# A change to a kernel

A Trainium2 kernel in Tile. Each change is traced through the code before it is run; then its result is given, and at the end why.

## The inputs

From the reference program:

~~~python
D_MODEL = 1024
BATCH = 1
SEQ = 512
DEPTH = 2
DEC_BATCH = 1
DEC_SEQ = 64
PAST_LEN = 256
CHUNK = 64
N_META = 16
D_RNN = D_MODEL
N_RNN_BLOCKS = 8
RNN_BLOCK = D_RNN // N_RNN_BLOCKS
CONV_W = 4
LRU_C = 8.0
N_HEADS = 8
HEAD_DIM = D_MODEL // (2 * N_HEADS)
V_DIM = 2 * HEAD_DIM
QK_W = N_HEADS * 2 * HEAD_DIM
D_ATT = N_HEADS * V_DIM
IN_COLS = 2 * D_RNN + 2 * QK_W + 2 * D_ATT + 2 * D_MODEL
Q_BLOCK = 128
ROPE_THETA = 10000.0
EPS = 1e-6
kernel_name = "hawk_diffattn_gated_stream_step"
F32 = jnp.float32
_drawn_inputs = setup_inputs
def setup_inputs(seed: int = 0) -> dict:
    key = jax.random.key(seed)
    ks = jax.random.split(key, 32)
    def nrm(k, shape, scale):
        return jax.random.normal(k, shape, F32) * scale
    u = jax.random.uniform(ks[12], (DEPTH, D_RNN), F32, 0.9, 0.999)
    return {
        "x_prompt": nrm(ks[0], (BATCH, SEQ, D_MODEL), 1.0),
        "x_sample": nrm(ks[1], (DEC_BATCH, DEC_SEQ, D_MODEL), 1.0),
        "cache_k": nrm(ks[2], (DEPTH, DEC_BATCH, PAST_LEN, N_HEADS, 2, HEAD_DIM), 1.0),
        "cache_v": nrm(ks[3], (DEPTH, DEC_BATCH, PAST_LEN, N_HEADS, V_DIM), 1.0),
        "state_conv": nrm(ks[4], (DEPTH, DEC_BATCH, CONV_W - 1, D_RNN), 1.0),
        "state_rnn": nrm(ks[5], (DEPTH, DEC_BATCH, D_RNN), 0.5),
        "meta_tokens": nrm(ks[6], (N_META, D_MODEL), 1.0),
        "norm_w": 1.0 + nrm(ks[7], (DEPTH, D_MODEL), 0.01),
        "w_in": nrm(ks[8], (DEPTH, D_MODEL, IN_COLS), D_MODEL ** -0.5),
        "conv_w": nrm(ks[9], (DEPTH, CONV_W, D_RNN), CONV_W ** -0.5),
        "conv_b": nrm(ks[10], (DEPTH, D_RNN), 0.01),
        "w_rg": nrm(ks[11], (DEPTH, N_RNN_BLOCKS, RNN_BLOCK, RNN_BLOCK), RNN_BLOCK ** -0.5),
        "b_rg": nrm(ks[13], (DEPTH, D_RNN), 0.01),
        "w_ig": nrm(ks[14], (DEPTH, N_RNN_BLOCKS, RNN_BLOCK, RNN_BLOCK), RNN_BLOCK ** -0.5),
        "b_ig": nrm(ks[15], (DEPTH, D_RNN), 0.01),
        "lru_lambda": jnp.log(u) - jnp.log1p(-u),
        "lambda_q1": nrm(ks[16], (DEPTH, HEAD_DIM), 0.1),
        "lambda_k1": nrm(ks[17], (DEPTH, HEAD_DIM), 0.1),
        "lambda_q2": nrm(ks[18], (DEPTH, HEAD_DIM), 0.1),
        "lambda_k2": nrm(ks[19], (DEPTH, HEAD_DIM), 0.1),
        "subln_w": 1.0 + nrm(ks[20], (DEPTH, V_DIM), 0.01),
        "w_proj_rnn": nrm(ks[21], (DEPTH, D_RNN, D_MODEL), D_RNN ** -0.5),
        "w_proj_att": nrm(ks[22], (DEPTH, D_ATT, D_MODEL), D_ATT ** -0.5),
        "w_out": nrm(ks[23], (DEPTH, D_MODEL, D_MODEL), D_MODEL ** -0.5),
        "final_norm_w": 1.0 + nrm(ks[24], (D_MODEL,), 0.01),
    }
def setup_inputs(seed=0):
    import zlib
    import numpy as np
    out = dict(_drawn_inputs(seed))
    spreads = {}
    factors = {'norm_w': 4.846,
     'b_rg': 8.0,
     'b_ig': 8.0,
     'lambda_q2': 2.682,
     'lambda_k2': 8.0,
     'subln_w': 8.0,
     'final_norm_w': 32.409,
     'cache_k': 8.0,
     'cache_v': 8.0,
     'conv_b': 4.622}
    for name, (base, spread) in spreads.items():
        noise = np.random.default_rng([zlib.crc32(name.encode()), seed]).standard_normal(out[name].shape)
        drawn = base * np.exp(spread * noise) if base else spread * noise
        out[name] = __import__('jax').numpy.asarray(drawn.astype(out[name].dtype))
    for name, factor in factors.items():
        out[name] = (out[name] * factor).astype(out[name].dtype)
    return out
~~~

## The kernel

This version passes the check below. Parts that the changes do not touch are left out, as marked.

~~~python
import math
from contextlib import ExitStack
import numpy as np
import concourse.bass as bass
import concourse.tile as tile
from concourse import mybir
from concourse._compat import with_exitstack
import concourse._compat as _compat
def _warn_once_fixed(msg, *args, **kwargs):
    kwargs.pop("level", None)
    pass
_compat.warn_once_per_call_stack = _warn_once_fixed
_compat.log.warn_once_per_call_stack = _warn_once_fixed
try:
    import concourse.bass as _b
    _b.log.warn_once_per_call_stack = _warn_once_fixed
except Exception:
    pass
FT = mybir.dt.float32
FR = mybir.dt.float32r
BF = mybir.dt.bfloat16
I32 = mybir.dt.int32
AF = mybir.ActivationFunctionType
OP = mybir.AluOpType
AX = mybir.AxisListType
D = 1024
DEPTH = 2
NS, NM, NF = 64, 16, 512
T = NS + NM + NF
PAST = 256
NH = 8
KT = 8
EPS = 1e-6
XR, ZR, QO, KO, VO, ZA, GR, GA = [i * 1024 for i in range(8)]
TW = 596
ARENA = 52
MASKED = -3.0e38
def f32(ap):
    return ap.bitcast(FT)
def type_segments(l, c0, n):
    bounds = ((0, 64, "S"), (64, 80, "M"), (80, T, "F")) if l == 0 else ((0, 16, "M"), (16, 80, "S"), (80, T, "F"))
    out = []
    for a, b, t in bounds:
        lo, hi = max(a, c0), min(b, c0 + n)
        if lo < hi:
            out.append((lo, hi - lo, t, lo - a))
    return out
CANON = {"S": 0, "M": 64, "F": 80}
def canon_segments(l, c0, n):
    if l == 0:
        return [(c0, n, c0)]
    return [(a, m, CANON[t] + i) for a, m, t, i in type_segments(l, c0, n)]
@with_exitstack
def tile_kernel(ctx, tc, I, O):
    nc = tc.nc
    V, S, P, PE, SY = nc.vector, nc.scalar, nc.gpsimd, nc.tensor, nc.sync
    ctx.enter_context(tc.manual_schedule())
    def pool(name, **kw):
        return tc.tile_pool(name=name, bufs=1, reuse_waits="tile", **kw)
# ... lines 60 to 63 left out
    dr = ctx.enter_context(tc.tile_pool(name="dr", bufs=1, space=bass.MemoryType.DRAM))
    ps = ctx.enter_context(pool("ps", space=bass.MemoryType.PSUM))
    def blk(name, dt=FT, w=T):
        return ar.tile([128, w], dt, name=name, tag="blk", bufs=ARENA)
    def ps_d():
        return ps.tile([128, 512], FT, name="pd", bufs=2)
    def ps_t():
        return ps.tile([128, 512], FT, name="pt", bufs=3)
    def ps_s():
        return ps.tile([128, 2, 512], FT, name="pss")
    def ps_o():
        return ps.tile([128, 512], FT, name="po")
    def small(name, n, dt=FT, bufs=2):
        return sm.tile([128, n], dt, name=name, bufs=bufs)
    seq, index = [], {}
    def add(key, *loads):
        index[key] = len(seq)
        seq.append(loads)
    def col(w, c):
        return w[:, c:c + 128].rearrange("(k p) c -> p k c", p=128)
    def order_rnn():
        return ["ga0", "ga1", "ga2", "ga3", "ga4", "ga5", "xr0", "zr0", "ga6", "xr1", "zr1", "ga7", "xr2", "zr2", "pa0",
                "xr3", "zr3", "pa1", "xr4", "zr4", "xr5", "zr5", "pa2", "xr6", "zr6", "xr7", "zr7", "pa3", "pa4",
                "pa5", "pa6", "pa7"]
    for l in range(DEPTH):
        win = I["w_in"][l]
        for h in range(NH):
            add((l, f"A{h}"), col(win, QO + 128 * h), col(win, KO + 128 * h))
            add((l, f"B{h}"))
            add((l, f"V{h}"), col(win, VO + 128 * h))
            add((l, f"Z{h}"), col(win, ZA + 128 * h))
        for nm in order_rnn():
            c = 128 * int(nm[2:])
            add((l, nm), col(I["w_proj_att"][l], c) if nm[:2] == "pa" else col(win, {"ga": GA, "xr": XR, "zr": ZR}[nm[:2]] + c))
        for j in range(KT):
            add((l, f"gr{j}"), col(win, GR + 128 * j))
# ... lines 100 to 106 left out
    def wdma(n):
        if n < len(seq):
            stg[n] = []
            for src in seq[n]:
                t = wp.tile([128, KT, 128], FT, name="stg", bufs=4)
                SY.dma_start(t, src)
                stg[n].append(t)
    def wparts(piece):
        n, q = divmod(piece, 2)
# ... lines 116 to 123 left out
        else:
            k = slice(4 * q, 4 * q + 4)
            yield stg[n][0][:, k], wt[n][0][:, k], wt[n][1][:, k]
    def whi(piece):
        n, q = divmod(piece, 2)
        if n < len(seq):
            if q == 0:
                wt[n] = [wp.tile([128, KT, 128], FR, name=x, bufs=3) for x in ("wh", "wl")]
            for src, hi, lo in wparts(piece):
                S.activation(hi, src, AF.Copy)
    def wlo(piece, E=V):
        if piece < 2 * len(seq):
            for src, hi, lo in wparts(piece):
                E.tensor_tensor(lo, src, f32(hi), op=OP.subtract)
    deferred = []
    def later(f):
        deferred.append(f)
    def flush():
        fs = deferred[:]
        deferred.clear()
        for f in fs:
            f()
    active = []
    def step():
        for g in list(active):
            try:
                next(g)
            except StopIteration:
                active.remove(g)
    upto = {}
    def ahead(f, last):
        for i in range(upto[f], last + 1):
            f(i)
        upto[f] = max(upto[f], last + 1)
    def dense(key, xs, evac, cols, hook=None, banks=(ps_d, ps_d)):
        n = index[key]
        single = len(cols) == 1
        ahead(wdma, n + 3 + single)
        wh, wl = wt[n]
        xh, xl = xs
        for hf, (c0, m) in enumerate(cols):
            p = banks[hf]()
            i = 0
            for k in range(KT):
                for a, b in ((wh, xh), (wh, xl), (wl, xh)):
                    PE.matmul(p[:, :m], a[:, k], b[k][:, c0:c0 + m], start=(i == 0), stop=(i == 23))
                    i += 1
            flush()
            if hook:
                hook(hf)
            evac(hf, c0, m, p)
            step()
            if single:
                ahead(whi, 2 * n + 5)
            ahead(wlo, 2 * n + (5 if single else hf + 3))
            ahead(whi, 2 * n + (6 if single else hf + 4))
        del wt[n]
    ALL = [(0, 296), (296, 296)]
    def live(l):
        return ALL if l == 0 else [(16, 288), (304, 288)]
    ident = cn.tile([128, 128], FT, name="ident")
    S.dma_start(ident, I["ident"])
    prm_in = blk("prm_in", w=256).rearrange("p (a b) -> p a b", a=2)
    def prow(c, r0, src, n, q=SY):
        q.dma_start(prm_in[r0:r0 + n, c, :], src)
    prow(0, 0, I["norm_w"].rearrange("l (j p) -> (l j) p", p=128), 16, S)
# ... lines 190 to 200 left out
    rc = cn.tile([128, T], FT, name="rc")
    rs = cn.tile([128, T], FT, name="rs")
    rb = cn.tile([128, T], FT, name="rb")
    def load_rope(l, q):
        for k, t in enumerate((rc, rs)):
            for c, n, src in canon_segments(l, 0, T):
                q.dma_start(t[:, c:c + n], I["rope"][k][:, src:src + n])
# ... lines 208 to 211 left out
    for i, nm in enumerate(("lambda_q1", "lambda_k1", "lambda_q2", "lambda_k2")):
# ... lines 213 to 223 left out
    ones = cn.tile([128, 128], FT, name="ones")
    V.memset(ones, 1.0)
    MAGIC = 0x5F3759DF
# ... lines 227 to 232 left out
        for _ in range(3):
# ... lines 234 to 241 left out
    TILES = [(80 + 128 * i, 128) for i in range(4)] + [(0, 80)]
    def rstd(ss, n=5, E=V):
        v = small("v5", 5)[:, :n]
        E.tensor_scalar(v, ss, 1.0 / D, EPS, op0=OP.mult, op1=OP.add)
        return rsqrt(v, n, E)
# ... lines 247 to 262 left out
    def set_rb(y, E=V):
        for t, (c, n) in enumerate(TILES):
            dg = sm.tile([128, 128], FT, name="dg", bufs=3)
            E.tensor_scalar(dg[:n, :n], ident[:n, :n], y[:n, t:t + 1], None, op0=OP.mult)
            p = ps_t()
            PE.matmul(p[:, :n], ones[:n, :], dg[:n, :n], start=True, stop=True)
            S.activation(rb[:, c:c + n], p[:, :n], AF.Copy)
        V.tensor_tensor(rc, rc, rb, op=OP.mult)
        V.tensor_tensor(rs, rs, rb, op=OP.mult)
    hsp = [dr.tile([KT, 128, T], FT, name=f"hsp{l}") for l in range(DEPTH)]
    prm = cn.tile([128, 2, 128], FT, name="prm")
    nw = cn.tile([128, 16], FT, name="nw")
    hb = cn.tile([128, 32], FT, name="hb")
    spc = cn.tile([128, 2, 16], FT, name="spc")
    lm = cn.tile([128, 8], FT, name="lm")
    msk = cn.tile([2, 416], BF, name="msk")
    def norm_w(l, j): return nw[:, 8 * l + j:8 * l + j + 1]
    def conv_w(l, k, j): return prm[:, 0, 16 + 32 * l + 8 * k + j:16 + 32 * l + 8 * k + j + 1]
    def conv_b(l, j): return prm[:, 0, 80 + 8 * l + j:80 + 8 * l + j + 1]
    def state_rnn(l, j): return prm[:, 1, 16 + 8 * l + j:16 + 8 * l + j + 1]
    def state_conv(l, k, j): return prm[:, 1, 32 + 24 * l + 8 * k + j:32 + 24 * l + 8 * k + j + 1]
    def half_brg(l, j): return hb[:, 8 * l + j:8 * l + j + 1]
    def half_big(l, j): return hb[:, 16 + 8 * l + j:16 + 8 * l + j + 1]
    def sp_m4(l, j): return spc[:, 0, 8 * l + j:8 * l + j + 1]
    def sp_p2(l, j): return spc[:, 1, 8 * l + j:8 * l + j + 1]
    def neg_lam(l): return lm[:, 4 + l:5 + l]
    def sub_w(l): return lm[:, 6 + l:7 + l]
    lam_init = [0.8 - 0.6 * math.exp(-0.3 * l) for l in range(DEPTH)]
    def parameter_steps():
        for _ in range(6):
# ... lines 293 to 312 left out
        for _ in range(8):
# ... lines 314 to 331 left out
        V.tensor_scalar(hb, prm[:, 0, 96:128], 0.5, None, op0=OP.mult)
    def split(x, c0=0, name="s"):
        hi, lo = blk(name + "h", FR), blk(name + "l", FR)
        S.activation(hi[:, c0:], x[:, c0:], AF.Copy)
        later(lambda: V.tensor_tensor(lo[:, c0:], x[:, c0:], f32(hi[:, c0:]), op=OP.subtract))
        return hi, lo
# ... lines 338 to 340 left out
    ss0 = cn.tile([128, 2, 5], FT, name="ss0")
# ... lines 342 to 348 left out
    def products(k, n):
        for u, hf, p in units:
            if u == n:
                c0, m = ALL[hf]
                for i, (a, b) in enumerate(((0, hwh), (0, hwl), (1, hwh))):
                    PE.matmul(p[:, :m], wt[n][a][:, k], b[k][:, c0:c0 + m], start=(k == 0 and i == 0),
                              stop=(k == KT - 1 and i == 2))
    def squares(g):
        for t, (c, n) in enumerate(TILES):
            if t < 3:
                S.activation(junk[0][:n], xt[t][g][:n], AF.Square, accum_out=ss0[:n, g, t:t + 1])
            else:
                V.scalar_tensor_tensor(junk[1][:n], xt[t][g][:n], 1.0, xt[t][g][:n], op0=OP.mult, op1=OP.mult,
                                       accum_out=ss0[:n, g, t:t + 1])
    def rows_to_channels(k):
        g, kk = divmod(k, 4)
        ks = slice(128 * kk, 128 * kk + 128)
        pa = ps_t()
        for t in range(4):
            PE.transpose(pa[:, 128 * t:128 * (t + 1)], xt[t][g][:, ks], ident)
        if kk == 0:
            pbs[g] = ps_o()
            for i in range(4):
                PE.transpose(pbs[g][:, 80 * i:80 * i + 80], xt[4][g][:80, 128 * i:128 * i + 128], ident[:80, :80])
        pb = pbs[g][:, 80 * kk:80 * kk + 80]
        hc = hcs[k]
        S.activation(hwh[k][:, 80:], pa, AF.Copy, scale=norm_w(0, k))
        S.activation(hwh[k][:, :80], pb, AF.Copy, scale=norm_w(0, k))
        if k % 2 == 0:
            V.tensor_copy(hc[:, 80:], pa)
            V.tensor_copy(hc[:, :80], pb)
        else:
            S.activation(hc[:, 80:], pa, AF.Copy)
            S.activation(hc[:, :80], pb, AF.Copy)
        V.scalar_tensor_tensor(hwl[k], hc, norm_w(0, k), f32(hwh[k]), op0=OP.mult, op1=OP.subtract)
    pbs = {}
    squares(0)
# ... lines 386 to 415 left out
    products(5, 0)
    products(6, 0)
    products(7, 0)
    set_rb(y0, P)
    for k in range(4, KT):
        products(k, 1)
    del wt[0], wt[1]
    wdma(4)
    upto.update({wdma: 5, wlo: 6, whi: 6})
    def head_steps(l, h, at, AM, VM, QF, KF, ck, cv, vT, zg, oa):
        nq_s = 80 if l == 0 else 64
        P.tensor_copy(VM[:, :, :NM], vT[:, 64:80].unsqueeze(1).to_broadcast([128, 4, NM]))
        kc = at.tile([128, PAST], FT, name="kc")
        pk = ps_o()
        for t in range(2):
            PE.transpose(pk[:, 128 * t:128 * (t + 1)], ck[:, t], ident)
        S.activation(kc, pk[:, :PAST], AF.Copy)
        yield
        ks = [at.tile([128, PAST + T], FR, name=f"ks{c}") for c in range(2)]
        qs = [blk(f"qs{c}", FR) for c in range(2)]
        ql = blk("ql", FR)
        a, b = slice(0, 64), slice(64, 128)
        def build(c):
            own, oth = (a, b) if c == 0 else (b, a)
            S.activation(ks[c][own, :PAST], kc[own], AF.Copy)
            S.activation(ks[c][own, PAST:], KF[own], AF.Copy)
            S.activation(qs[c][own], QF[own], AF.Copy)
            S.activation(qs[c][oth], QF[own], AF.Copy)
            def lows():
                V.tensor_tensor(ks[c][oth, :PAST], kc[own], f32(ks[c][own, :PAST]), op=OP.subtract)
                V.tensor_tensor(ks[c][oth, PAST:], KF[own], f32(ks[c][own, PAST:]), op=OP.subtract)
                V.tensor_tensor(ql[own], QF[own], f32(qs[c][own]), op=OP.subtract)
            later(lows)
        Z = at.tile([128, 2, 5], FT, name="Z", bufs=2)
        ss = at.tile([128, 5], FT, name="ss", bufs=2)
        P.memset(Z, 1.0)
        P.memset(ss, 1.0)
        AT, PT, pcs = {}, {}, {}
        def scores(p, slot, c, q0, nq, k0, n, mask):
            hi = a if c == 0 else b
            nn = max(n, 256)
            PE.matmul(p[:nq, slot, :nn], qs[c][:, q0:q0 + nq], ks[c][:, k0:k0 + nn], start=True, stop=False)
            if mask == "S":
                PE.matmul(p[:nq, slot, :n], msk[:, :80], msk[:, 80:80 + n], start=False, stop=False)
            PE.matmul(p[:nq, slot, :nn], ql[hi, q0:q0 + nq], ks[c][hi, k0:k0 + nn], start=False, stop=True)
        def combine(i, nq, n):
            rz = at.tile([128, 1], FT, name="rz", bufs=2)
            V.reciprocal(rz[:nq], Z[:nq, 1, i:i + 1])
            V.scalar_tensor_tensor(rz[:nq], rz[:nq], neg_lam(l)[:nq], Z[:nq, 0, i:i + 1], op0=OP.mult, op1=OP.mult)
            AT[i] = blk("AT")
            p0, p1 = pcs[i, 0], pcs[i, 1]
            m = NM if i < 4 else 0
            if m:
                V.scalar_tensor_tensor(AM[:, i, :m], p1[:, :m], rz, p0[:, :m], op0=OP.mult, op1=OP.add)
            V.scalar_tensor_tensor(AT[i][:nq, m:n], p1[:nq, m:n], rz[:nq], p0[:nq, m:n], op0=OP.mult, op1=OP.add)
        def S_step(i, c=None):
            if i < 4:
                q0, nq, k0, n, mask = 80 + 128 * i, 128, PAST + 64, 16 + 128 * (i + 1), "F"
            else:
                q0, nq, k0 = 0, nq_s, 0
                n, mask = (336, "S") if l == 0 else (320, None)
            p = ps_s()
            nm = at.tile([128, 2], FT, name="nm", bufs=2)
            if c is None:
                for cc in range(2):
                    scores(p, cc, cc, q0, nq, k0, n, mask)
                if mask == "F":
                    V.memset(p[:64, :, n - 64:n], MASKED)
                V.tensor_reduce(nm[:nq], p[:nq, :, :n], axis=AX.X, op=OP.max, negate=True)
                for cc in range(2):
                    pcs[i, cc] = blk("P")
                    S.activation(pcs[i, cc][:nq, :n], p[:nq, cc, :n], AF.Exp, bias=nm[:nq, cc:cc + 1],
                                 accum_out=Z[:nq, cc, i:i + 1])
                later(lambda: combine(i, nq, n))
            else:
                scores(p, 0, c, q0, nq, k0, 264, None)
                scores(p, 1, c, q0, nq, k0 + 264, 264, None)
                V.memset(p[:64, 1, 200:264], MASKED)
                V.tensor_reduce(nm[:, :1], p[:, :, :264], axis=AX.XY, op=OP.max, negate=True)
                pcs[i, c] = blk("P")
                S.activation(pcs[i, c][:, :528].rearrange("p (a b) -> p a b", a=2), p[:, :, :264], AF.Exp,
                             bias=nm[:, :1], accum_out=Z[:, c, i:i + 1])
                if c == 1:
                    later(lambda: combine(i, 128, 528))
        def T_step(i):
            t = PT[i] = at.tile([128, i + 1 if i < 4 else 3, 128], FT, name=f"PT{i}")
            A = AT[i]
            pa = ps_t()
            if i < 4:
                for j in range(i + 1):
                    PE.transpose(pa[:, 128 * j:128 * (j + 1)], A[:, 16 + 128 * j:144 + 128 * j], ident)
                S.activation(t.rearrange("p a b -> p (a b)"), pa[:, :128 * (i + 1)], AF.Copy)
            else:
                nq = nq_s
                for j in range(2):
                    PE.transpose(pa[:, 128 * j:128 * j + nq], A[:nq, 128 * j:128 * (j + 1)], ident[:nq, :nq])
                PE.transpose(pa[:nq, 256:256 + nq], A[:nq, 256:256 + nq], ident[:nq, :nq])
                pv = pa.rearrange("p (a b) -> p a b", b=128)
                S.activation(t[:, 0:2, :nq], pv[:, 0:2, :nq], AF.Copy)
                V.tensor_copy(t[:nq, 2, :nq], pv[:nq, 2, :nq])
        def PV_step(i, p):
            t, nq = PT[i], 128 if i < 4 else nq_s
            if i < 4:
                o, r = p[:, :128], slice(32 * i, 32 * i + NM)
                PE.matmul(o, PM[r], vm[r], start=True, stop=False)
                for j in range(i + 1):
                    PE.matmul(o, t[:, j], vt[:, j], start=False, stop=(j == i))
            else:
                for j in range(2):
                    PE.matmul(p[:nq, :128], t[:, j, :nq], cv[:, j], start=(j == 0), stop=False)
                PE.matmul(p[:nq, :128], t[:nq, 2, :nq], vt[:nq, 4], start=False, stop=True)
            V.tensor_copy(oraw[:nq, i], p[:nq, :128])
            sq = at.tile([128, 128], FT, name="sq")
            S.activation(sq[:nq], oraw[:nq, i], AF.Square, accum_out=ss[:nq, i:i + 1])
        build(0)
        yield
        build(1)
        yield
        kt = at.tile([128, 608], FT, name="kt")
        V.transpose(kt[:, 0:576], KF[:, 0:576])
        V.transpose(kt[:, 576:608], KF[:, 560:592])
        nk = O["new_k_prompt"][l, 0, :, h].rearrange("t c d -> t (c d)")
        ns = O["new_k_sample"][l, 0, :, h].rearrange("t c d -> t (c d)")
        for g in range(4):
            r, c = slice(32 * g, 32 * g + 32), slice(32 * g, 32 * g + 32)
            SY.dma_start(nk[0:512, c].rearrange("(b i) j -> i b j", i=32), kt[r, 64:576].rearrange("p (b j) -> p b j", j=32))
            SY.dma_start(ns[:, c].rearrange("(b i) j -> i b j", i=32), kt[r, 0:64].rearrange("p (b j) -> p b j", j=32))
            SY.dma_start(nk[496:528, c], kt[r, 576:608])
        S_step(3, 0)
        yield
        vt = at.tile([128, 5, 128], FT, name="vt")
        vm = at.tile([128, 128], FT, name="vm")
        pa = ps_t()
        for j in range(4):
            PE.transpose(pa[:, 128 * j:128 * (j + 1)], vT[:, 80 + 128 * j:208 + 128 * j], ident)
        pb = ps_t()
        PE.transpose(pb[:80, :128], vT[:, :80], ident)
        PE.transpose(pb[:, 128:256], VM.rearrange("p a b -> p (a b)"), ident)
        S.activation(vt[:, 0:4].rearrange("p a b -> p (a b)"), pa, AF.Copy)
        V.tensor_copy(vt[:80, 4], pb[:80, :128])
        V.tensor_copy(vm, pb[:, 128:256])
        nv = O["new_v_prompt"][l, 0, :, h, :]
        SY.dma_start(nv[16:].rearrange("(j p) e -> p j e", p=128), vt[:, 0:4])
        SY.dma_start(nv[:16], vm[:16])
        SY.dma_start(O["new_v_sample"][l, 0, :, h, :], vt[:64, 4])
        S_step(3, 1)
        yield
        S_step(2)
        yield
        oraw = at.tile([128, 5, 128], FT, name="oraw")
        S_step(1)
        T_step(3)
        yield
        S_step(0)
        T_step(2)
        yield
        S_step(4)
        T_step(1)
        yield
        T_step(0)
        PM = at.tile([128, 128], FT, name="PM")
        pm = ps_t()
        PE.transpose(pm[:, :128], AM.rearrange("p a b -> p (a b)"), ident)
        V.tensor_copy(PM, pm[:, :128])
        yield
        T_step(4)
        PV_step(3, ps_o())
        PV_step(2, ps_t())
        yield
        PV_step(1, ps_o())
        PV_step(0, ps_t())
        yield
        PV_step(4, ps_t())
        rz0 = at.tile([128, 5], FT, name="rz0", bufs=2)
        V.reciprocal(rz0, Z[:, 0])
        yield
        v = at.tile([128, 5], FT, name="vv", bufs=2)
        P.tensor_tensor(v, ss, rz0, op=OP.mult)
        P.tensor_tensor(v, v, rz0, op=OP.mult)
        P.tensor_scalar(v, v, 1.0 / 128, EPS, op0=OP.mult, op1=OP.add)
        y = rsqrt(v, 5, P)
        P.tensor_tensor(y, y, rz0, op=OP.mult)
        yield
        yield
        on = at.tile([128, 5, 128], FT, name="on")
        P.tensor_tensor(on[:, 0:4], oraw[:, 0:4], y[:, 0:4].unsqueeze(2).to_broadcast([128, 4, 128]), op=OP.mult)
        P.tensor_scalar(on[:nq_s, 4], oraw[:nq_s, 4], y[:nq_s, 4:5], None, op0=OP.mult)
        yield
        pa = ps_t()
        for i in range(4):
            PE.transpose(pa[:, 128 * i:128 * (i + 1)], on[:, i], ident)
        pb = ps_t()
        PE.transpose(pb[:, :nq_s], on[:nq_s, 4], ident[:nq_s, :nq_s])
        o = oa[h] = blk("oa")
        c0 = 0 if l == 0 else 16
        V.scalar_tensor_tensor(o[:, 80:], pa, sub_w(l), zg[:, 80:], op0=OP.mult, op1=OP.mult)
        V.scalar_tensor_tensor(o[:, c0:80], pb[:, :nq_s], sub_w(l), zg[:, c0:80], op0=OP.mult, op1=OP.mult)
    def head(l, h, at, AM, VM, hw, oa, hook, after):
        ck = at.tile([128, 2, 128], FT, name="ck", bufs=2)
        SY.dma_start(ck, I["cache_k"][l, 0, :, h].rearrange("(t p) c d -> p t (c d)", p=128))
        cv = at.tile([128, 2, 128], FT, name="cv", bufs=3)
        SY.dma_start(cv, I["cache_v"][l, 0, :, h, :].rearrange("(t p) e -> p t e", p=128))
        QF, KF, vT, zt, zg = [None] * 5
        t1, t2, t3, t4 = [None] * 4
        def evac_a(hf, c0, m, p):
            nonlocal t1, t4
            if hf == 0:
                t1, t4 = blk("t1"), blk("t4")
            for a, n, cc in canon_segments(l, c0, m):
                V.tensor_tensor(t1[:, cc:cc + n], p[:, a - c0:a - c0 + n], rc[:, a:a + n], op=OP.mult)
                V.tensor_tensor(t4[:, cc:cc + n], p[:, a - c0:a - c0 + n], rs[:, a:a + n], op=OP.mult)
        def evac_b(hf, c0, m, p):
            nonlocal t2, t3, QF, KF
            if hf == 0:
                t2, t3, QF, KF = blk("t2"), blk("t3"), blk("QF"), blk("KF")
            for a, n, cc in canon_segments(l, c0, m):
                V.tensor_tensor(t2[:, cc:cc + n], p[:, a - c0:a - c0 + n], rs[:, a:a + n], op=OP.mult)
                V.tensor_tensor(t3[:, cc:cc + n], p[:, a - c0:a - c0 + n], rc[:, a:a + n], op=OP.mult)
            cs = slice(c0, c0 + m)
            for g in range(4):
                dst, r0 = (QF, KF)[g // 2], 64 * (g % 2)
                rows = slice(32 * g, 32 * g + 32)
                P.tensor_tensor(dst[r0:r0 + 32, cs], t1[rows, cs], t2[rows, cs], op=OP.subtract)
                P.tensor_tensor(dst[r0 + 32:r0 + 64, cs], t3[rows, cs], t4[rows, cs], op=OP.add)
        def evac_v(hf, c0, m, p):
            nonlocal vT
            if hf == 0:
                vT = blk("vT")
            for a, n, cc in canon_segments(l, c0, m):
                V.tensor_tensor(vT[:, cc:cc + n], p[:, a - c0:a - c0 + n], rb[:, a:a + n], op=OP.mult)
        def evac_z(hf, c0, m, p):
            nonlocal zt, zg
            if hf == 0:
                zt, zg = blk("zt"), blk("zg")
            silu(zt, zg, c0, m, p)
        if l == 0 and h == 0:
            def evac_ab(hf):
                if hf == 0:
                    ahead(whi, 7)
                    ahead(wlo, 6)
                    active.append(parameter_steps())
                for i, (c0, m) in enumerate(ALL):
                    (evac_a, evac_b)[hf](i, c0, m, units[2 * hf + i][2])
            dense((l, f"V{h}"), hw, evac_v, ALL, evac_ab, (ps_o, ps_t))
            for k in range(KT):
                SY.dma_start(hsp[0][k], hcs[k])
            hcs.clear()
        elif hook:
            held = []
            def hold(hf, c0, m, p):
                held.append((hf, c0, m, p))
            def evac_ab(hf, c0, m, p):
                hold(hf, c0, m, p)
                if hf == 0:
                    after()
                    for x in held[:2]:
                        evac_a(*x)
                else:
                    for x in held[2:]:
                        evac_b(*x)
            dense((l, f"A{h}"), hw, hold, ALL, hook)
            two = ps_s()
            dense((l, f"B{h}"), hw, evac_ab, ALL, None, (lambda: two[:, 0], lambda: two[:, 1]))
            dense((l, f"V{h}"), hw, evac_v, ALL)
        else:
            dense((l, f"A{h}"), hw, evac_a, ALL)
            dense((l, f"B{h}"), hw, evac_b, ALL)
            dense((l, f"V{h}"), hw, evac_v, ALL)
        dense((l, f"Z{h}"), hw, evac_z, live(l))
        active.append(head_steps(l, h, at, AM, VM, QF, KF, ck, cv, vT, zg, oa))
    def silu(zt, zg, c0, m, p):
        cs = slice(c0, c0 + m)
        V.tensor_tensor(zt[:, cs], p[:, :m], rb[:, cs], op=OP.mult)
        S.activation(zg[:, cs], zt[:, cs], AF.Tanh, scale=0.5)
        later(lambda: V.scalar_tensor_tensor(zg[:, cs], zg[:, cs], 1.0, zt[:, cs], op0=OP.add, op1=OP.mult))
    def rnn_steps(l, j, xb, zg, orr, NSt, rp):
        def rblk(name, dt=FT):
            return rp.tile([128, TW], dt, name=name, tag="r", bufs=9)
        gw = rp.tile([128, 2, 128], FT, name="gw", bufs=2)
        SY.dma_start(gw[:, 0], I["w_rg"][l, j])
        SY.dma_start(gw[:, 1], I["w_ig"][l, j])
        xc = rblk("xc")
        P.tensor_scalar(xc, xb[:, 0:TW], conv_w(l, 0, j), conv_b(l, j), op0=OP.mult, op1=OP.add)
# ... lines 699 to 704 left out
        gh = rp.tile([128, 2, 128], FR, name="gh", bufs=2)
        gl = rp.tile([128, 2, 128], FR, name="gl", bufs=2)
        xh, xl = rblk("xh", FR), rblk("xl", FR)
        S.activation(xh, xc, AF.Copy)
        S.activation(gh, gw, AF.Copy)
        P.tensor_tensor(gl, gw, f32(gh), op=OP.subtract)
        yield
        V.tensor_tensor(xl, xc, f32(xh), op=OP.subtract)
        yield
        tg = []
        for g, bias in ((0, half_brg(l, j)), (1, half_big(l, j))):
            p = ps_s()
            for i, (w, x) in enumerate(((gh, xh), (gh, xl), (gl, xh))):
                for hf in range(2):
                    PE.matmul(p[:, hf, :298], w[:, g], x[:, 298 * hf:298 * hf + 298], start=(i == 0), stop=(i == 2))
            t = rblk(f"tg{g}")
            S.activation(t.rearrange("p (a b) -> p a b", a=2), p[:, :, :298], AF.Tanh, bias=bias, scale=0.5)
            tg.append(t)
            yield
        v, u = tg
        e, q, a = rblk("e"), rblk("q"), v
        S.activation(e, v, AF.Exp, bias=sp_m4(l, j), scale=sp_m4(l, j))
        S.activation(v, v, AF.Tanh, bias=sp_p2(l, j), scale=sp_p2(l, j))
        S.activation(q, v, AF.Sqrt)
        V.scalar_tensor_tensor(u, u, 1.0, xc, op0=OP.add, op1=OP.mult)
        yield
        V.scalar_tensor_tensor(a, e, 1.0, v, op0=OP.add, op1=OP.mult)
        P.tensor_scalar(a, a, -1.0, 1.0, op0=OP.mult, op1=OP.add)
        yield
        V.scalar_tensor_tensor(e, e, 1.0, q, op0=OP.add, op1=OP.mult)
        yield
        V.scalar_tensor_tensor(u, e, 0.5, u, op0=OP.mult, op1=OP.mult)
# ... lines 737 to 744 left out
        for c, n, t0 in (((0, 64, 531), (64, 528, 0)) if l == 0 else ((16, 64, 531), (80, 512, 16))):
            V.scalar_tensor_tensor(o[:, c:c + n], hs[:, t0:t0 + n], 0.5, zg[:, c:c + n], op0=OP.mult, op1=OP.mult)
    def split_steps(xs, out, c0, name, per=1):
        for i in range(KT):
            out[i] = split(xs[i], c0, name)
            xs[i] = None
            if i % per == per - 1:
                yield
    hw = (hwh, hwl)
    hook = after = None
    for l in range(DEPTH):
        last = l == DEPTH - 1
        lc0 = 0 if l == 0 else 16
        oa, orr = [None] * KT, [None] * KT
        oas, ors = [None] * KT, [None] * KT
        ats = ExitStack()
        at = ats.enter_context(pool(f"at{l}"))
        AM, VM = [at.tile([128, 4, 32], FT, name=x) for x in ("AM", "VM")]
        P.memset(AM, 0.0)
        P.memset(VM, 0.0)
        for h in range(NH):
            head(l, h, at, AM, VM, hw, oa, hook, after)
            hook = after = None
        tga = [None] * KT
        ready, rp, rps = [], None, ExitStack()
        NSt = None
        def chains():
            done, since = 0, 99
            while done < KT:
                since += 1
                if ready and since >= 4:
                    active.append(rnn_steps(l, *ready.pop(0), orr, NSt, rp))
                    done, since = done + 1, 0
                yield
        for nm in order_rnn():
            j = int(nm[2:])
            if nm.startswith("ga"):
                def evac(hf, c0, m, p):
                    if hf == 0:
                        tga[j] = blk("tg")
                    cs = slice(c0, c0 + m)
                    V.tensor_tensor(tga[j][:, cs], p[:, :m], rb[:, cs], op=OP.mult)
                    S.activation(tga[j][:, cs], tga[j][:, cs], AF.Tanh, scale=0.5)
                dense((l, nm), hw, evac, live(l))
            elif nm.startswith("pa"):
                if nm == "pa0":
                    assert all(x is not None for x in oas)
                    flush()
                    oax = ([x[0] for x in oas], [x[1] for x in oas])
                    oas = None
                def evac(hf, c0, m, p):
                    cs = slice(c0, c0 + m)
                    V.scalar_tensor_tensor(tga[j][:, cs], tga[j][:, cs], 1.0, p[:, :m], op0=OP.add, op1=OP.mult)
                dense((l, nm), oax, evac, live(l))
            elif nm.startswith("xr"):
                base = {"M": 3, "F": 19, "S": 534}
                xb = blk("xb", w=600)
# ... lines 802 to 805 left out
                def evac(hf, c0, m, p):
                    for a, n, ty, i in type_segments(l, c0, m):
                        V.tensor_tensor(xb[:, base[ty] + i:base[ty] + i + n], p[:, a - c0:a - c0 + n], rb[:, a:a + n],
                                        op=OP.mult)
                dense((l, nm), hw, evac, ALL)
            else:
                zt, zg = None, None
                def evac(hf, c0, m, p):
                    nonlocal_z(hf)
                    silu(zz[0], zz[1], c0, m, p)
                zz = [None, None]
                def nonlocal_z(hf):
                    if hf == 0:
                        zz[0], zz[1] = blk("zt"), blk("zg")
                dense((l, nm), hw, evac, live(l))
                ready.append((j, xb, zz[1]))
            if rp is None and not active:
                ats.close()
                rp = rps.enter_context(pool(f"rp{l}"))
                NSt = rp.tile([128, 2, 32], FT, name="NSt")
                active.append(chains())
                active.append(split_steps(oa, oas, lc0, "oa"))
        del oax
        def states_out():
            yield
            p = ps_t()
            PE.transpose(p[:64, :128], NSt.rearrange("p a b -> p (a b)"), ident)
            no = rp.tile([64, 128], FT, name="no")
            S.activation(no, p[:64, :128], AF.Copy)
            for t, nm in enumerate(("prompt", "sample")):
                SY.dma_start(O["new_conv_" + nm][l, 0].rearrange("k (j p) -> (k j) p", p=128), no[32 * t:32 * t + 24])
                SY.dma_start(O["new_rnn_" + nm][l, 0].rearrange("(j p) -> j p", p=128), no[32 * t + 24:32 * t + 32])
            rps.close()
        tgr = [None] * KT
        stage = 0
        for j in range(KT):
            def evac(hf, c0, m, p):
                if hf == 0:
                    tgr[j] = blk("tg")
                cs = slice(c0, c0 + m)
                V.tensor_tensor(tgr[j][:, cs], p[:, :m], rb[:, cs], op=OP.mult)
                S.activation(tgr[j][:, cs], tgr[j][:, cs], AF.Tanh, scale=0.5)
# ... lines 848 to 858 left out
            def evac(hf, c0, m, p):
                if hf == 0:
                    mh.append(blk("mh", FR))
                    ml.append(blk("ml", FR))
                cs = slice(c0, c0 + m)
                x, y = tgr[j], tga[j]
                V.scalar_tensor_tensor(x[:, cs], x[:, cs], 1.0, p[:, :m], op0=OP.add, op1=OP.mult)
                V.tensor_tensor(y[:, cs], x[:, cs], y[:, cs], op=OP.add)
                S.activation(mh[j][:, cs], y[:, cs], AF.Copy, scale=0.5)
                lo = (lambda y, hi, lo: lambda: V.scalar_tensor_tensor(lo, y, 0.5, f32(hi), op0=OP.mult, op1=OP.subtract))(
                    y[:, cs], mh[j][:, cs], ml[j][:, cs])
                later(lo)
# ... lines 871 to 876 left out
        def load_h(part, j):
            if j == KT:
                part, j = part + 1, 0
            if part < (2 if last else 1):
                hos[part, j] = blk("ho")
                c0, m = ((16, 320), (336, 256))[part] if last else (0, T)
                SY.dma_start(hos[part, j][:, c0:c0 + m], hsp[l][j][:, c0:c0 + m])
        load_h(0, 0)
        if not last:
# ... lines 886 to 914 left out
            yy, after = [], lambda: set_rb(yy[0])
            def hook(hf, acc=acc):
                if hf == 0:
                    yy.append(sums([acc], TILES))
        else:
            fin = ctx.enter_context(pool("fin"))
            Y = fin.tile([128, 5, D], FT, name="Y")
            fwr = fin.tile([8, 128], FT, name="fwr")
            SY.dma_start(fwr, I["final_norm_w"].rearrange("(j p) -> j p", p=128))
            fw = fin.tile([128, 8], FT, name="fw")
# ... lines 925 to 928 left out
            def to_tokens(j, x, tiles):
                p = ps_t()
                for i, (t, c) in enumerate(tiles):
                    n = 64 if t == 4 else 128
                    PE.transpose(p[:n, 128 * i:128 * (i + 1)], x[:, c:c + n], ident)
                t = tiles[0][0]
                S.activation(Y[:, t:t + 2, 128 * j:128 * (j + 1)], p[:, :256].rearrange("p (a b) -> p a b", b=128), AF.Copy)
                if len(tiles) == 3:
                    V.tensor_copy(Y[:64, 4, 128 * j:128 * (j + 1)], p[:64, 256:384])
            def token_step(j, x, tiles):
                to_tokens(j, x, tiles)
                yield
            def scale_out(t, y, i, E, q, c):
                n = 64 if t == 4 else 128
                if E is S:
                    S.activation(Y[:n, t, c], Y[:n, t, c], AF.Copy, scale=y[:n, i:i + 1])
                else:
                    E.tensor_scalar(Y[:n, t, c], Y[:n, t, c], y[:n, i:i + 1], None, op0=OP.mult)
                dst = O["y_prompt"][0, 128 * t:128 * (t + 1), c] if t < 4 else O["y_sample"][0][:, c]
                q.dma_start(dst, Y[:n, t, c])
            def first_out(xs, tiles):
                yield
                y = sums(xs, [(c, 64 if t == 4 else 128) for t, c in tiles])
                yield
                for i, (t, c) in enumerate(tiles):
                    scale_out(t, y, i, V, SY, slice(0, D))
                    yield
# ... lines 956 to 985 left out
_INS = ["x_prompt", "x_sample", "cache_k", "cache_v", "state_conv", "state_rnn", "meta_tokens", "norm_w", "w_in",
        "conv_w", "conv_b", "w_rg", "b_rg", "w_ig", "b_ig", "lru_lambda", "lambda_q1", "lambda_k1", "lambda_q2",
        "lambda_k2", "subln_w", "w_proj_rnn", "w_proj_att", "w_out", "final_norm_w"]
_OUTS = [("y_prompt", (1, 512, 1024)), ("y_sample", (1, 64, 1024)), ("new_k_prompt", (2, 1, 528, 8, 2, 64)),
# ... lines 990 to 992 left out
def _constants():
# ... lines 994 to 998 left out
    rope = np.stack([np.tile(np.cos(ang), (4, 1)), np.tile(np.sin(ang), (4, 1))]).astype(np.float32)
# ... lines 1000 to 1006 left out
def kernel(**inputs):
# ... lines 1008 to 1010 left out
    arrays, I, O = {}, {}, {}
    data = {name: np.ascontiguousarray(inputs[name]) for name in _INS}
    data.update(_constants())
    for name, a in data.items():
        arrays[f"in_{name}_dram"] = a
        I[name] = nc.dram_tensor(f"in_{name}_dram", a.shape, mybir.dt.from_np(a.dtype), kind="ExternalInput").ap()
    for name, shape in _OUTS:
        O[name] = nc.dram_tensor(f"out_{name}_dram", shape, FT, kind="ExternalOutput").ap()
# ... lines 1019 to 1023 left out
~~~

## The check

Each version is built for the chip and then run in the instruction-level simulator with its race detector on. The run must end, and the outputs must be finite and agree with the reference within bounds. A version can fail by a data race, a semaphore race, a deadlock, NaN or inf, wrong values, a read of memory that it has not written, or a refusal by the build. The simulator fills memory that was never written with NaN and refuses most reads of bytes that still belong to an earlier tile. Tile gives a tile its slot at its first write; tiles of one tag take their slots in the order in which the code first writes them, while other ready work may be reordered; a deadlock over slots is found when the kernel is built. The race detector takes semaphore waits and drains, with what follows from them, as order. Queue order serves between TensorE's matmuls and transposes, except in the row-tile case below; on another engine it does not order a compute instruction's write after an earlier compute instruction's read, whatever the distance. It also counts as data races, when nothing orders them, two engines on one PSUM bank and 32-partition quadrant, reads included; two matmuls from different row tiles of one tiling mode into one bank and quadrant; and two Pool instructions in which different Q7 cores both read or both write the same 16 partitions, the cores being counted from each operand's start partition. A wait on an engine's compute instruction covers its earlier compute instructions. Most reads of SBUF or PSUM bytes last written under another tensor's name are refused, padding included.

## Change 1, to the kernel above

~~~diff
--- before.py
+++ after.py
@@ -33,7 +33,7 @@
 EPS = 1e-6
 XR, ZR, QO, KO, VO, ZA, GR, GA = [i * 1024 for i in range(8)]
 TW = 596
-ARENA = 52
+ARENA = 51
 MASKED = -3.0e38
 def f32(ap):
     return ap.bitcast(FT)
@@ -82,9 +82,8 @@
     def col(w, c):
         return w[:, c:c + 128].rearrange("(k p) c -> p k c", p=128)
     def order_rnn():
-        return ["ga0", "ga1", "ga2", "ga3", "ga4", "ga5", "xr0", "zr0", "ga6", "xr1", "zr1", "ga7", "xr2", "zr2", "pa0",
-                "xr3", "zr3", "pa1", "xr4", "zr4", "xr5", "zr5", "pa2", "xr6", "zr6", "xr7", "zr7", "pa3", "pa4",
-                "pa5", "pa6", "pa7"]
+        return ("ga0 ga1 ga2 ga3 ga4 ga5 ga6 xr0 zr0 ga7 xr1 zr1 xr2 zr2 xr3 zr3 pa0 pa1 xr4 zr4 xr5 zr5 pa2 "
+                "xr6 zr6 xr7 zr7 pa3 pa4 pa5 pa6 pa7").split()
     for l in range(DEPTH):
         win = I["w_in"][l]
         for h in range(NH):
@@ -422,14 +421,10 @@
     del wt[0], wt[1]
     wdma(4)
     upto.update({wdma: 5, wlo: 6, whi: 6})
-    def head_steps(l, h, at, AM, VM, QF, KF, ck, cv, vT, zg, oa):
+    def head_steps(l, h, at, AM, QF, KF, ck, cv, vT, zg, oa):
         nq_s = 80 if l == 0 else 64
-        P.tensor_copy(VM[:, :, :NM], vT[:, 64:80].unsqueeze(1).to_broadcast([128, 4, NM]))
         kc = at.tile([128, PAST], FT, name="kc")
-        pk = ps_o()
-        for t in range(2):
-            PE.transpose(pk[:, 128 * t:128 * (t + 1)], ck[:, t], ident)
-        S.activation(kc, pk[:, :PAST], AF.Copy)
+        V.transpose(kc, ck.rearrange("p b j -> p (b j)"))
         yield
         ks = [at.tile([128, PAST + T], FR, name=f"ks{c}") for c in range(2)]
         qs = [blk(f"qs{c}", FR) for c in range(2)]
@@ -438,12 +433,12 @@
         def build(c):
             own, oth = (a, b) if c == 0 else (b, a)
             S.activation(ks[c][own, :PAST], kc[own], AF.Copy)
-            S.activation(ks[c][own, PAST:], KF[own], AF.Copy)
+            S.activation(ks[c][own, PAST:], KF[own, :T], AF.Copy)
             S.activation(qs[c][own], QF[own], AF.Copy)
             S.activation(qs[c][oth], QF[own], AF.Copy)
             def lows():
                 V.tensor_tensor(ks[c][oth, :PAST], kc[own], f32(ks[c][own, :PAST]), op=OP.subtract)
-                V.tensor_tensor(ks[c][oth, PAST:], KF[own], f32(ks[c][own, PAST:]), op=OP.subtract)
+                V.tensor_tensor(ks[c][oth, PAST:], KF[own, :T], f32(ks[c][own, PAST:]), op=OP.subtract)
                 V.tensor_tensor(ql[own], QF[own], f32(qs[c][own]), op=OP.subtract)
             later(lows)
         Z = at.tile([128, 2, 5], FT, name="Z", bufs=2)
@@ -524,61 +519,56 @@
                 for j in range(2):
                     PE.matmul(p[:nq, :128], t[:, j, :nq], cv[:, j], start=(j == 0), stop=False)
                 PE.matmul(p[:nq, :128], t[:nq, 2, :nq], vt[:nq, 4], start=False, stop=True)
-            V.tensor_copy(oraw[:nq, i], p[:nq, :128])
+            S.activation(oraw[:nq, i], p[:nq, :128], AF.Copy)
             sq = at.tile([128, 128], FT, name="sq")
             S.activation(sq[:nq], oraw[:nq, i], AF.Square, accum_out=ss[:nq, i:i + 1])
         build(0)
         yield
         build(1)
         yield
-        kt = at.tile([128, 608], FT, name="kt")
-        V.transpose(kt[:, 0:576], KF[:, 0:576])
-        V.transpose(kt[:, 576:608], KF[:, 560:592])
-        nk = O["new_k_prompt"][l, 0, :, h].rearrange("t c d -> t (c d)")
-        ns = O["new_k_sample"][l, 0, :, h].rearrange("t c d -> t (c d)")
+        S_step(3, 0)
+        yield
+        S_step(3, 1)
+        kv = at.tile([128, 38, 32], FT, name="kv")
+        kvd = dr.tile([2, 608, 128], FT, name=f"kv{l}{h}")
+        V.transpose(kv[:, 19:].rearrange("p a b -> p (a b)"), vT)
+        yield
+        S_step(2)
+        V.transpose(kv[:, :19].rearrange("p a b -> p (a b)"), KF)
+        yield
         for g in range(4):
-            r, c = slice(32 * g, 32 * g + 32), slice(32 * g, 32 * g + 32)
-            SY.dma_start(nk[0:512, c].rearrange("(b i) j -> i b j", i=32), kt[r, 64:576].rearrange("p (b j) -> p b j", j=32))
-            SY.dma_start(ns[:, c].rearrange("(b i) j -> i b j", i=32), kt[r, 0:64].rearrange("p (b j) -> p b j", j=32))
-            SY.dma_start(nk[496:528, c], kt[r, 576:608])
-        S_step(3, 0)
+            r = slice(32 * g, 32 * g + 32)
+            SY.dma_start(kvd.rearrange("x (b i) c -> i (x b) c", i=32)[:, :, r], kv[r])
+        S_step(1)
+        T_step(3)
         yield
         vt = at.tile([128, 5, 128], FT, name="vt")
         vm = at.tile([128, 128], FT, name="vm")
-        pa = ps_t()
-        for j in range(4):
-            PE.transpose(pa[:, 128 * j:128 * (j + 1)], vT[:, 80 + 128 * j:208 + 128 * j], ident)
-        pb = ps_t()
-        PE.transpose(pb[:80, :128], vT[:, :80], ident)
-        PE.transpose(pb[:, 128:256], VM.rearrange("p a b -> p (a b)"), ident)
-        S.activation(vt[:, 0:4].rearrange("p a b -> p (a b)"), pa, AF.Copy)
-        V.tensor_copy(vt[:80, 4], pb[:80, :128])
-        V.tensor_copy(vm, pb[:, 128:256])
-        nv = O["new_v_prompt"][l, 0, :, h, :]
-        SY.dma_start(nv[16:].rearrange("(j p) e -> p j e", p=128), vt[:, 0:4])
-        SY.dma_start(nv[:16], vm[:16])
-        SY.dma_start(O["new_v_sample"][l, 0, :, h, :], vt[:64, 4])
-        S_step(3, 1)
-        yield
-        S_step(2)
-        yield
-        oraw = at.tile([128, 5, 128], FT, name="oraw")
-        S_step(1)
-        T_step(3)
-        yield
+        SY.dma_start(vt[:, 0:4], kvd[1, 80:T].rearrange("(j p) e -> p j e", p=128))
+        SY.dma_start(vt[:80, 4], kvd[1, :80])
+        for i in range(4):
+            SY.dma_start(vm[32 * i:32 * i + NM], kvd[1, 64:80])
         S_step(0)
         T_step(2)
         yield
         S_step(4)
         T_step(1)
         yield
+        for x, nm in enumerate("kv"):
+            for a, n, br in ((64, NM + NF, "prompt"), (0, NS, "sample")):
+                dst = O[f"new_{nm}_{br}"][l, 0, :, h]
+                if x == 0:
+                    dst = dst.rearrange("t c d -> t (c d)")
+                SY.dma_start(dst, kvd[x, a:a + n])
         T_step(0)
         PM = at.tile([128, 128], FT, name="PM")
         pm = ps_t()
         PE.transpose(pm[:, :128], AM.rearrange("p a b -> p (a b)"), ident)
-        V.tensor_copy(PM, pm[:, :128])
+        S.activation(PM, pm[:, :128], AF.Copy)
         yield
         T_step(4)
+        oraw = at.tile([128, 5, 128], FT, name="oraw")
+        P.memset(oraw[64:, 4], 0.0)
         PV_step(3, ps_o())
         PV_step(2, ps_t())
         yield
@@ -597,22 +587,31 @@
         P.tensor_tensor(y, y, rz0, op=OP.mult)
         yield
         yield
-        on = at.tile([128, 5, 128], FT, name="on")
+        on = oraw
         P.tensor_tensor(on[:, 0:4], oraw[:, 0:4], y[:, 0:4].unsqueeze(2).to_broadcast([128, 4, 128]), op=OP.mult)
         P.tensor_scalar(on[:nq_s, 4], oraw[:nq_s, 4], y[:nq_s, 4:5], None, op0=OP.mult)
         yield
-        pa = ps_t()
-        for i in range(4):
-            PE.transpose(pa[:, 128 * i:128 * (i + 1)], on[:, i], ident)
-        pb = ps_t()
-        PE.transpose(pb[:, :nq_s], on[:nq_s, 4], ident[:nq_s, :nq_s])
+        ob = at.tile([128, 20, 32], FT, name="ob")
+        V.transpose(ob.rearrange("p a b -> p (a b)"), on.rearrange("p a b -> p (a b)"))
+        yield
+        od = dr.tile([32, 20, 4, 32], FT, name=f"od{l}{h}")
+        for g in range(4):
+            SY.dma_start(od[:, :, g], ob[32 * g:32 * g + 32])
+        yield
         o = oa[h] = blk("oa")
         c0 = 0 if l == 0 else 16
-        V.scalar_tensor_tensor(o[:, 80:], pa, sub_w(l), zg[:, 80:], op0=OP.mult, op1=OP.mult)
-        V.scalar_tensor_tensor(o[:, c0:80], pb[:, :nq_s], sub_w(l), zg[:, c0:80], op0=OP.mult, op1=OP.mult)
-    def head(l, h, at, AM, VM, hw, oa, hook, after):
-        ck = at.tile([128, 2, 128], FT, name="ck", bufs=2)
-        SY.dma_start(ck, I["cache_k"][l, 0, :, h].rearrange("(t p) c d -> p t (c d)", p=128))
+        ov = od.rearrange("r (i a) q t -> r i a (q t)", a=4)
+        for g in range(4):
+            SY.dma_start(o[32 * g:32 * g + 32, 80:].rearrange("r (i t) -> r i t", t=128), ov[:, :4, g])
+        SY.dma_start(o[:, c0:80], ov[:, 4, :, :nq_s].rearrange("r a t -> a r t"))
+        yield
+        yield
+        V.scalar_tensor_tensor(o[:, c0:], o[:, c0:], sub_w(l), zg[:, c0:], op0=OP.mult, op1=OP.mult)
+    def head(l, h, at, AM, hw, oa, hook, after):
+        ck = at.tile([128, 8, 32], FT, name="ck", bufs=2)
+        kin = I["cache_k"][l, 0, :, h].rearrange("(b i) c d -> i b (c d)", i=32)
+        for g in range(4):
+            SY.dma_start(ck[32 * g:32 * g + 32], kin[:, :, 32 * g:32 * g + 32])
         cv = at.tile([128, 2, 128], FT, name="cv", bufs=3)
         SY.dma_start(cv, I["cache_v"][l, 0, :, h, :].rearrange("(t p) e -> p t e", p=128))
         QF, KF, vT, zt, zg = [None] * 5
@@ -627,7 +626,8 @@
         def evac_b(hf, c0, m, p):
             nonlocal t2, t3, QF, KF
             if hf == 0:
-                t2, t3, QF, KF = blk("t2"), blk("t3"), blk("QF"), blk("KF")
+                t2, t3, QF, KF = blk("t2"), blk("t3"), blk("QF"), blk("KF", w=608)
+                P.memset(KF[:, T:], 0.0)
             for a, n, cc in canon_segments(l, c0, m):
                 V.tensor_tensor(t2[:, cc:cc + n], p[:, a - c0:a - c0 + n], rs[:, a:a + n], op=OP.mult)
                 V.tensor_tensor(t3[:, cc:cc + n], p[:, a - c0:a - c0 + n], rc[:, a:a + n], op=OP.mult)
@@ -640,7 +640,8 @@
         def evac_v(hf, c0, m, p):
             nonlocal vT
             if hf == 0:
-                vT = blk("vT")
+                vT = blk("vT", w=608)
+                P.memset(vT[:, T:], 0.0)
             for a, n, cc in canon_segments(l, c0, m):
                 V.tensor_tensor(vT[:, cc:cc + n], p[:, a - c0:a - c0 + n], rb[:, a:a + n], op=OP.mult)
         def evac_z(hf, c0, m, p):
@@ -682,7 +683,7 @@
             dense((l, f"B{h}"), hw, evac_b, ALL)
             dense((l, f"V{h}"), hw, evac_v, ALL)
         dense((l, f"Z{h}"), hw, evac_z, live(l))
-        active.append(head_steps(l, h, at, AM, VM, QF, KF, ck, cv, vT, zg, oa))
+        active.append(head_steps(l, h, at, AM, QF, KF, ck, cv, vT, zg, oa))
     def silu(zt, zg, c0, m, p):
         cs = slice(c0, c0 + m)
         V.tensor_tensor(zt[:, cs], p[:, :m], rb[:, cs], op=OP.mult)
@@ -759,11 +760,10 @@
         oas, ors = [None] * KT, [None] * KT
         ats = ExitStack()
         at = ats.enter_context(pool(f"at{l}"))
-        AM, VM = [at.tile([128, 4, 32], FT, name=x) for x in ("AM", "VM")]
+        AM = at.tile([128, 4, 32], FT, name="AM")
         P.memset(AM, 0.0)
-        P.memset(VM, 0.0)
         for h in range(NH):
-            head(l, h, at, AM, VM, hw, oa, hook, after)
+            head(l, h, at, AM, hw, oa, hook, after)
             hook = after = None
         tga = [None] * KT
         ready, rp, rps = [], None, ExitStack()
~~~

### Trace

1. Hunks in order.
- `ARENA` 52 → 51: slots of tag "blk".
- `order_rnn`: ga6 moves ahead of xr0, ga7 ahead of xr1, and pa0 moves behind zr3.
- `head_steps`: VM goes. `kc` comes from `V.transpose` of a re-laid `ck`, so the `ps_o` tile goes too.
- `build` reads `KF[own, :T]`.
- `PV_step` evacuates on S.
- kt and the vT PE transposes are replaced by `kv`, a DRAM tile `kvd`, and loads of vt and vm from it. Outputs go DRAM to DRAM.
- `oraw` gets a P memset, and `on = oraw`.
- PE transposes of `on` become `ob` → `od` (DRAM) → `o`.
- `ck` is loaded by four DMAs.
- KF and vT are 608 wide with tails zeroed on P.

2. Arena bytes. The largest blk was xb, 600·4 = 2400 B; it is now 608·4 = 2432 B. 52·2400 = 124800 and 51·2432 = 124032, so −768. In `at`: kt 2432 → kv 4864, VM −512, on 2560 → ob 2560, giving +1920. Net +1152 B.
Printed tiles: arena 124032; at 34624 with small tiles padded to 32 B; wp 16384 + 24576 = 40960; cn 10400; dg and v5 1600. The sum is 211616, against about 208 KiB (about 212,800). The small tiles of rsqrt are in left-out lines, at about 32 B a slot. The printed total fits with about 1,200 bytes to spare; 52 slots would have overflowed. Likely to fit, not proved.

3. Does `kc` equal the old transposed cache? `ck[32g+i, b, j]` = cache[32b+i, 32g+j]. The Trainium skill's Vector engine page says the transpose works on independent 32×32 blocks. Block (g, b) gives kc[32g+j, 32b+i] = cache[32b+i, 32g+j], channel by token. For g=3, b=7, i=31 the token is 255, the last. Correct.

4. `kv`: the KF transpose gives kv[32g+i, b, j] = KF[32g+j, 32b+i], b = 0..18. `kvd.rearrange("x (b i) c -> i (x b) c", i=32)`: x steps 608·128 = 77824 and b steps 4096, with 19·4096 = 77824, so (x b) is one regular dim of 38. The slice is [32, 38, 32], as is kv[r]. vT sits in blocks 19..37, hence kvd[1]. Every byte of kvd is written, since the tails 592..607 come from `P.memset(KF[:, T:], 0.0)` and its vT twin. All sixteen spare columns therefore have a writer under their own tile name.

5. Readers of kvd: `vt[:, 0:4]` takes tokens 80..591, vt[:80, 4] takes 0..79, and vm rows 32i..32i+15 take the meta tokens 64..79. PV_step reads only `vm[r]` with those 16 rows, so the other rows stay unread. Outputs: prompt 64..591 = 528 rows, sample 0..63. The old code put canonical 64..575 at nk[0:512] and 560..591 at nk[496:528], which is the same. The skill's DMA page warns that a DMA reading an earlier DMA's bytes needs its semaphore. kvd is a Tile tile, so the write-then-read dependence is tracked and waited on.

6. Does T_step(3) find AT[3]? S_step(3,1) is segment 5; its combine is queued by `later` and flushed in the next dense half, before segment 6. T_step(3) is in segment 7. T2 in 8 follows S2 in 6, T1 in 9 follows S1 in 7, T0 in 10 follows S0 in 8, T4 in 11 follows S4 in 9. PV starts in 11, after the vt load of 8.

7. `P.memset(oraw[64:, 4], 0.0)`: cores 0..3 write partitions 64..127. For l=0, `P.tensor_scalar(on[:nq_s, 4], ...)` with nq_s=80 has core 4 writing 64..79, a different core on the same bytes. Is that ordered? `S.activation(oraw[:nq, i], ...)` writes those rows after waiting on the memset, and the tensor_scalar waits on S. Ordered. For l=1, nq_s=64 and the rows are disjoint. The next head's memset waits on the `ob` transpose, which followed the tensor_scalar. Rows 80..127 (64..127 for l=1) are zeros at the transpose.

8. P.memset of KF's tail against evac_b's writes by cores 0 and 1 into rows such as 64..95: the columns differ (592..607 against 0..591), so the bytes are disjoint. The older `P.memset(Z, 1.0)` over all partitions stands in front of the same writes with no wait visible between them; the check also counts 16 partitions that different Q7 cores both write, whatever the columns. Left as a small risk.

9. `ob[32g+r, 4i+a, t]` = on[32g+t, i, 32a+r]. od[r, q, g, t] receives it. `ov[r, i, a, (g t)]`. `o[32g+r, 80+128i+t]` takes ov[r, i, g, t], where g is now the channel group: correct. The sample part: the source `ov[:, 4, :, :nq_s].rearrange("r a t -> a r t")` is [4, 32, nq_s] while `o[:, c0:80]` is [128, nq_s]. Element counts agree (128·80 for l=0, 128·64 for l=1), and in order row 32a+r gets channel 32a+r. The a and r strides are 128 and 2560, so they cannot merge. Would the builder refuse unequal ranks? No printed line settles it. The partition-stepping warning concerns an SBUF-side pattern with partitions in a later dim; here the written SBUF pattern keeps partitions in dim 0. An open risk, values correct.

10. bufs=1 reuse across heads, eight steps a head: when head h+1 is in segment k, head h is in k+8. oraw is written in 11 against 19, ob read in 18 and rewritten in 25, kv rewritten in 13 after its DMA of 7. Program order always has the last read ahead.

11. Tail: head 7 now has 21 segments. ga0..ga6 give 14 steps, xr0 16, zr0 18, ga7 20, and xr1's first half ends it. rp opens after xr1. split_steps then runs in zr1, xr2, zr2, xr3: eight steps, plus zr3. The `oas` assert at pa0 holds, and its flush makes the lows.

12. Slots. At pa0: hw 16, oas 16, tga 8, zg or rnn outputs 4, xb about 2, so about 46. At zr7's first write: 16+16+8, seven zg or outputs, xb6, xb7, zt, zg7 = 51. In the old order, launch 7 came at step 37 with pa7 ending at 46; now it is 33 and 42, the same lead of nine. The chains therefore end as before, and 51 holds narrowly; allocations inside rnn_steps are partly left out.

13. Final `V.scalar_tensor_tensor(o[:, c0:], ...)`: columns c0..79 and 80..591 come from the five DMAs. For l=1 columns 0..15 are unwritten, but this op and split start at 16. zg covers live(l). Closed.

14. Weighing: no certain fault. The riskiest new access is the cross-core rewrite of oraw rows 64..79, closed by `S.activation(oraw[:nq, i], p[:nq, :128], AF.Copy)` between the two Pool writes. What remains is the unequal-rank DMA into `o[:, c0:80]` and the tight arena. The expectation is that it passes.

Verdict before the run: it passes the check (chance of passing: 69 in 100).

### Result

The version passed the check.

## Why change 1 passed

A near version deadlocked:

~~~text
DeadlockException: Deadlock detected!
Tile oraw_1553 (needed by I-1554, InstMemset from kernel.py::562) is waiting for a slot of tag 'oraw' (without tag= or offset=, a tile's tag is its name) of pool 'at0' (bufs=1); all of that tag's slots are held by oraw_1001.
If the tiles on a line above must be live at the same time, raise bufs= for their tag or give some of them another tag.
  line 1030, in kernel: with tile.TileContext(nc) as tc:
~~~

From that version to this one (the hunks that bear on the fault; 5 others are left out):

~~~diff
--- before.py
+++ after.py
@@ -543,43 +530,44 @@
         yield
         S_step(3, 1)
-        vb = blocked(vT)
-        vd = dr.tile([608, 128], FT, name=f"vd{l}{h}")
-        blocks_out(vb, 0, 19, vd)
+        kv = at.tile([128, 38, 32], FT, name="kv")
+        kvd = dr.tile([2, 608, 128], FT, name=f"kv{l}{h}")
+        V.transpose(kv[:, 19:].rearrange("p a b -> p (a b)"), vT)
+        yield
+        S_step(2)
+        V.transpose(kv[:, :19].rearrange("p a b -> p (a b)"), KF)
+        yield
+        for g in range(4):
+            r = slice(32 * g, 32 * g + 32)
+            SY.dma_start(kvd.rearrange("x (b i) c -> i (x b) c", i=32)[:, :, r], kv[r])
+        S_step(1)
+        T_step(3)
+        yield
         vt = at.tile([128, 5, 128], FT, name="vt")
         vm = at.tile([128, 128], FT, name="vm")
-        SY.dma_start(vt[:, 0:4], vd[80:T].rearrange("(j p) e -> p j e", p=128))
-        SY.dma_start(vt[:80, 4], vd[:80])
-        SY.dma_start(vm.rearrange("(i r) e -> i r e", r=32)[:, :NM], vd[64:80].unsqueeze(0).to_broadcast([4, NM, 128]))
-        yield
-        S_step(2)
-        kt = blocked(KF)
-        nk = O["new_k_prompt"][l, 0, :, h].rearrange("t c d -> t (c d)")
-        blocks_out(kt, 0, 2, O["new_k_sample"][l, 0, :, h].rearrange("t c d -> t (c d)"))
-        blocks_out(kt, 2, 18, nk[:512])
-        tail_out(kt, 18, nk[512:])
-        yield
+        SY.dma_start(vt[:, 0:4], kvd[1, 80:T].rearrange("(j p) e -> p j e", p=128))
+        SY.dma_start(vt[:80, 4], kvd[1, :80])
+        for i in range(4):
+            SY.dma_start(vm[32 * i:32 * i + NM], kvd[1, 64:80])
+        S_step(0)
+        T_step(2)
+        yield
+        S_step(4)
+        T_step(1)
+        yield
+        for x, nm in enumerate("kv"):
+            for a, n, br in ((64, NM + NF, "prompt"), (0, NS, "sample")):
+                dst = O[f"new_{nm}_{br}"][l, 0, :, h]
+                if x == 0:
+                    dst = dst.rearrange("t c d -> t (c d)")
+                SY.dma_start(dst, kvd[x, a:a + n])
+        T_step(0)
+        PM = at.tile([128, 128], FT, name="PM")
+        pm = ps_t()
+        PE.transpose(pm[:, :128], AM.rearrange("p a b -> p (a b)"), ident)
+        S.activation(PM, pm[:, :128], AF.Copy)
+        yield
+        T_step(4)
         oraw = at.tile([128, 5, 128], FT, name="oraw")
         P.memset(oraw[64:, 4], 0.0)
-        S_step(1)
-        T_step(3)
-        yield
-        S_step(0)
-        T_step(2)
-        yield
-        S_step(4)
-        T_step(1)
-        yield
-        nv = O["new_v_prompt"][l, 0, :, h, :]
-        SY.dma_start(nv[16:].rearrange("(j p) e -> p j e", p=128), vt[:, 0:4])
-        SY.dma_start(nv[:16], vm[:16])
-        SY.dma_start(O["new_v_sample"][l, 0, :, h, :], vt[:64, 4])
-        T_step(0)
-        PM = at.tile([128, 128], FT, name="PM")
-        pm = at.tile([128, 4, 32], FT, name="pm")
-        V.transpose(pm.rearrange("p a b -> p (a b)"), AM.rearrange("p a b -> p (a b)"))
-        for g in range(4):
-            SY.dma_start(PM.rearrange("(i r) q -> r i q", r=32)[:NM, :, 32 * g:32 * g + 32], pm[32 * g:32 * g + NM])
-        yield
-        T_step(4)
         PV_step(3, ps_o())
         PV_step(2, ps_t())
~~~

The easiest place to break was the single `oraw` slot (`bufs=1`). `on = oraw` keeps the tile alive until `V.transpose(ob...)`, in segment 17 of `head_steps`.

The passing version puts `oraw = at.tile(...)` and `P.memset(oraw[64:, 4], 0.0)` after `T_step(4)`, in segment 11. The next head's memset then falls in this head's segment 19, two after the last read.

The near version had the memset before `S_step(1)`, in segment 7. The next head's memset came in segment 15, ahead of the Pool multiplies on `on` (16) and the transpose (17). That memset needed the slot; its release needed Pool work written behind it. The message names this wait: `oraw_1553`, needed by the `InstMemset` I-1554, with `oraw_1001` holding the slot. It does not print the rest of the cycle, which is read from the code; the near version's segments 12 to 17 lie outside the printed hunks and are taken as in the passing version.

Two rules of Tile's decide: a slot is taken at the first write, in code order within a tag, as stated with the check; and under `tc.manual_schedule()` each engine issues its instructions in written order, so a write that needs a slot which only later work on its engine frees is a deadlock. In the kernel before the change, `oraw` was also named in segment 7 but first written in `PV_step` in segment 11, and `on` had its own tile. That protected it.

The trace in hindsight. The forecast was right. Step 10 decided it: it set `oraw` at "11 against 19", which is exactly the margin the near version lost (7 against 15, last read in 17). It spot-checked only `oraw`, `ob` and `kv`; the `vt` slot also holds, written in 8, last read in 13, rewritten in 16. One clause is false: step 11 says that the flush at pa0 makes the lows. The last split is queued in the second half of xr3, and the first `flush()` inside zr3's `dense` runs it, so all the lows are made before pa0's own flush; the conclusion that they are ready at pa0 stands.

Step 2's bytes recount to 211616, but leave out the slots of `rsqrt`; step 12 rests on the partly left-out `rnn_steps`. Step 8's disjoint bytes do not decide: different Q7 cores both write partitions 64..79 there, which the check counts as a data race when nothing orders them. The result settles, for builder and simulator, the doubts on space, arena slots, the unequal-rank DMA into `o[:, c0:80]`, and the tail memsets. No chip run is shown.

To carry over. When an early memset or an alias such as `on = oraw` lengthens the life of a `bufs=1` tile in staggered generators, count segments from first write to last read and compare with the distance between two starts.
